# A change to a kernel

A Trainium2 kernel in Tile for eight cores. Each change is traced through the code before it is run; then its result is given, and at the end why.

## The inputs

From the reference program:

~~~python
D_MODEL = 1024
BATCH = 1
SEQ = 1024
DEPTH = 1
ATT_HEADS = 4
ATT_QK_DIM = 64
ATT_V_DIM = 2 * ATT_QK_DIM
ATT_WIDTH = ATT_HEADS * ATT_V_DIM
Q_BLOCK = 128
NEG_LOGIT = -1e30
REL_BUCKETS = 32
REL_MAX_DIST = 128
LRU_WIDTH = 512
LRU_BLOCKS = 8
LRU_BLOCK_W = LRU_WIDTH // LRU_BLOCKS
LRU_CONV = 4
LRU_C = 8.0
SC_WIDTH = 512
SC_CONV = 3
CF_WIDTH = 512
CF_CONV = 31
N_BRANCH = 4
BRANCH_WIDTH = 512
FFN_HIDDEN = -(-8 * D_MODEL // (3 * 256)) * 256
PLE_DIM = 256
EPS = 1e-6
IN_WIDTHS = (ATT_WIDTH, ATT_WIDTH, ATT_WIDTH,
             LRU_WIDTH, LRU_WIDTH,
             SC_WIDTH, SC_WIDTH, SC_WIDTH,
             CF_WIDTH, CF_WIDTH,
             N_BRANCH * D_MODEL)
IN_TOTAL = sum(IN_WIDTHS)
kernel_name = "hybrid_parallel_gated_mixers"
_first_inputs = setup_float32
_narrow_inputs = setup_float32
~~~

The reference program's inputs, by name, type and shape, before any split over the cores:

~~~text
x: bfloat16 [1, 1024, 1024]
p: bfloat16 [1, 1, 1024, 256]
rel_bias: bfloat16 [32, 4]
g_pre_mix: bfloat16 [1, 1024]
w_in: bfloat16 [1, 1024, 9216]
att_lambda: bfloat16 [1, 4, 64]
att_subnorm_g: bfloat16 [1, 128]
lru_conv_w: bfloat16 [1, 4, 512]
lru_conv_b: bfloat16 [1, 512]
lru_wa: bfloat16 [1, 8, 64, 64]
lru_ba: bfloat16 [1, 8, 64]
lru_wx: bfloat16 [1, 8, 64, 64]
lru_bx: bfloat16 [1, 8, 64]
lru_lambda: bfloat16 [1, 512]
sc_conv_w: bfloat16 [1, 3, 512]
cf_conv_w: bfloat16 [1, 31, 512]
cf_conv_b: bfloat16 [1, 512]
cf_ln_g: bfloat16 [1, 512]
cf_ln_b: bfloat16 [1, 512]
gate_b: bfloat16 [1, 4, 1024]
w_branch: bfloat16 [1, 4, 512, 1024]
w_o: bfloat16 [1, 1024, 1024]
g_post_mix: bfloat16 [1, 1024]
g_pre_ffn: bfloat16 [1, 1024]
w_ffn_in: bfloat16 [1, 1024, 5632]
w_ffn_out: bfloat16 [1, 2816, 1024]
g_post_ffn: bfloat16 [1, 1024]
w_ple_in: bfloat16 [1, 256, 1024]
g_ple: bfloat16 [1, 1024]
w_ple_gate: bfloat16 [1, 1024, 1024]
~~~

## The kernel

This version passes the check below.

~~~python
import math
from contextlib import ExitStack
import numpy as np
import concourse.bass as bass
from concourse import mybir
from concourse.libnrt import logical_to_physical_core_id
from concourse.libnrt import CoreAddress, get_dma_mask_from_physical
from concourse.masks import make_identity
A = mybir.AluOpType
AF = mybir.ActivationFunctionType
AX = mybir.AxisListType
BF = mybir.dt.bfloat16
F32 = mybir.dt.float32
GROUP = [list(range(8))]
ALL = ("core_a", "core_b", "hbm")
EPS = 1e-6
S = 1024
D = 1024
FH = 2816
EVAC = (0, 4, 1, 5, 2, 6, 3, 7)
def input_shard_spec():
    last = (None, None, ALL)
    return {
        "x": (None, ALL, None),
        "rel_bias": (None, ("core_a", "core_b")),
        "p": (None, None, ALL, None),
        "lru_conv_w": last,
        "lru_conv_b": (None, ALL),
        "lru_wa": (None, ALL, None, None),
        "lru_ba": (None, ALL, None),
        "lru_wx": (None, ALL, None, None),
        "lru_bx": (None, ALL, None),
        "lru_lambda": (None, ALL),
        "sc_conv_w": last,
        "cf_conv_w": last,
        "cf_conv_b": (None, ALL),
        "cf_ln_g": (None, ALL),
        "cf_ln_b": (None, ALL),
        "gate_b": last,
        "w_branch": (None, None, None, ALL),
    }
def bucket_table():
    m = np.arange(640)
    d = 383 - m
    n = np.maximum(d, 0)
    nf = np.maximum(n, 1).astype(np.float32)
    large = 16 + (np.log(nf / np.float32(16)) / np.float32(math.log(8.0)) * np.float32(16)).astype(np.int32)
    b = np.where(n < 16, n, np.minimum(large, 31))
    t = np.zeros((33, 640), np.float32)
    ok = d >= 0
    t[b[ok], m[ok]] += 8.0
    t[31, m[ok]] -= 8.0
    t[32, ~ok] = -1e30
    return t
def kernel(tc, ins, outs):
    nc = tc.nc
    ins = {k: v[tuple(slice(None) for _ in v.shape)] for k, v in ins.items()}
    pid = nc.partition_id()
    par_pe = nc.tensor.partition_id() % 2
    hd = pid // 2
    x = ins["x"][0]
    out = outs[0][0]
    win = ins["w_in"][0].rearrange("(k p) c -> p k c", p=128)
    table = nc.inline_tensor(bucket_table())
    def act(out, in_, func, **kw):
        return nc.scalar.activation(out=out, in_=in_, func=func, **kw)
    def stt(out, in0, scalar, in1, op0, op1, **kw):
        return nc.vector.scalar_tensor_tensor(out=out, in0=in0, scalar=scalar, in1=in1, op0=op0, op1=op1, **kw)
    def ts(out, in0, s1, op0, s2=None, op1=None, eng=None):
        e = eng or nc.vector
        if op1 is None:
            return e.tensor_scalar(out=out, in0=in0, scalar1=s1, scalar2=None, op0=op0)
        return e.tensor_scalar(out=out, in0=in0, scalar1=s1, scalar2=s2, op0=op0, op1=op1)
    def tt(out, in0, in1, op, eng=None):
        return (eng or nc.vector).tensor_tensor(out=out, in0=in0, in1=in1, op=op)
    def mm(out, lhsT, rhs, start, stop, **kw):
        return nc.tensor.matmul(out, lhsT=lhsT, rhs=rhs, start=start, stop=stop, **kw)
    PE = mybir.EngineType.PE
    KB = 1024
    with ExitStack() as top:
        cp = top.enter_context(tc.tile_pool(name="const", bufs=1))
        bp = top.enter_context(tc.tile_pool(name="big", bufs=1))
        tp = top.enter_context(tc.tile_pool(name="tmp", bufs=2))
        dp = top.enter_context(tc.tile_pool(name="dram", bufs=1, space=bass.MemoryType.DRAM))
        def at(off, shape, dt, name, **kw):
            return bp.tile(list(shape), dt, name=name, offset=off, **kw)
        xown = cp.tile([128, D], BF, name="xown")
        nc.sync.dma_start(out=xown[:], in_=x)
        ident = cp.tile([128, 128], BF, name="ident")
        make_identity(nc, ident[:])
        mhalf = cp.tile([128, 8], F32, name="mhalf")
        nc.vector.memset(mhalf[:], -0.5)
        def rsqrt(out, ss, scale, n=1, eps=EPS):
            t = tp.tile([128, n], F32, name=f"rs_t{n}")
            ts(t[:], ss, scale, A.mult, eps, A.add)
            return nc.gpsimd.tensor_tensor(out=out, in0=t[:], in1=mhalf[:, 0:n], op=A.pow)
        prm = cp.tile([45, 64], BF, name="prm")
        rows = [
            ("cf_conv_w", 31), ("lru_conv_w", 4), ("sc_conv_w", 3), ("lru_conv_b", 1), ("cf_conv_b", 1),
            ("cf_ln_g", 1), ("cf_ln_b", 1), ("lru_ba", 1), ("lru_bx", 1), ("lru_lambda", 1),
        ]
        prm2 = cp.tile([8, 128], BF, name="prm2")
        prm3 = cp.tile([21, 128], BF, name="prm3")
        tab = cp.tile([33, 640], BF, name="tab")
        rb = cp.tile([33, 1], BF, name="rb")
        nc.vector.memset(rb[:], 1.0)
        wab = cp.tile([128, 2, 128], BF, name="wab")
        nc.vector.memset(wab[:], 0.0)
        nc.scalar.dma_start(out=prm2[:], in_=ins["g_pre_mix"].rearrange("o (k p) -> (o k) p", p=128))
        nc.scalar.dma_start(out=rb[0:32, :], in_=ins["rel_bias"])
        nc.gpsimd.dma_start(out=tab[:], in_=table[:])
        r0 = 0
        idx = {}
        late = []
        for nm, n in rows:
            src = ins[nm][0] if n > 1 or nm in ("lru_ba", "lru_bx") else ins[nm]
            if r0 < 39:
                nc.gpsimd.dma_start(out=prm[r0:r0 + n, :], in_=src)
            else:
                late.append((r0, n, src))
            idx[nm] = r0
            r0 += n
        prmT = cp.tile([128, 45], F32, name="prmT")
        gpmT = cp.tile([128, 8], F32, name="gpmT")
        prm3T = cp.tile([128, 21], F32, name="prm3T")
        gate_hb = cp.tile([128, 4], F32, name="gate_hb")
        sg8 = cp.tile([128, 1], F32, name="sg8")
        nlam = cp.tile([128, 1], F32, name="nlam")
        band = cp.tile([128, 384], BF, name="band")
        hb = cp.tile([128, 8], F32, name="hb")
        alam = cp.tile([128, 4, 64], BF, name="alam")
        ebr = cp.tile([128, D], BF, name="ebr")
        MT = cp.tile([128, 8, 128], BF, name="MT")
        gpm = cp.tile([128, D], BF, name="gpm")
        gpf = cp.tile([128, D], BF, name="gpf")
        def P(nm, off=0):
            return prmT[:, idx[nm] + off:idx[nm] + off + 1]
        hT = [at((80 + 4 * a) * KB, [128, 8, 2, 128], BF, f"hT{a}") for a in range(4)]
        def H(k, h):
            return hT[k // 2][:, 4 * h:4 * h + 4, k % 2, :]
        dg2 = at(64 * KB + 1792, [128, 2, 16, 64], BF, "dg2")
        feats = {}
        gated = []
        names = ["lru_x", "lru_g", "sc_b", "sc_c", "sc_x", "cf_a", "cf_g"]
        def late_dma(**kw):
            gated.append(nc.sync.dma_start(**kw))
        def load_w(key, col, off, start=nc.sync.dma_start):
            t = at(off, [128, 8, 128], BF, f"w_{key}")
            start(out=t[:], in_=win[:, :, bass.ds(col, 128)])
            feats[key] = t
        def load_f(key):
            i = names.index(key)
            t = at((54 + i) * KB, [128, 8, 64], BF, f"w_{key}")
            gated.append(nc.sync.dma_start(out=t[:], in_=win[:, :, bass.ds(pid * 64 + 1536 + 512 * i, 64)]))
            feats[key] = t
        load_w("k", hd * 128 + 512, 48 * KB)
        load_w("q", hd * 128, 50 * KB)
        load_w("v", hd * 128 + 1024, 52 * KB)
        for r0, n, src in late:
            nc.sync.dma_start(out=prm[r0:r0 + n, :], in_=src)
        nc.sync.dma_start(out=prm3[0:4, :], in_=ins["gate_b"][0])
        nc.sync.dma_start(out=prm3[4:5, :], in_=ins["att_subnorm_g"])
        nc.sync.dma_start(out=prm3[5:13, :], in_=ins["g_pre_ffn"].rearrange("o (k p) -> (o k) p", p=128))
        nc.sync.dma_start(out=prm3[13:21, :], in_=ins["g_ple"].rearrange("o (k p) -> (o k) p", p=128))
        nc.sync.dma_start(out=alam[:].rearrange("p a b -> p (a b)"),
                          in_=ins["att_lambda"].rearrange("o a b -> o (a b)").broadcast_to([128, 256]))
        for k in ("cf_g", "cf_a", "lru_x", "lru_g"):
            load_f(k)
        for h in range(2):
            for j, nm in enumerate(("lru_wa", "lru_wx")):
                late_dma(out=wab[h * 64:(h + 1) * 64, j, h * 64:(h + 1) * 64], in_=ins[nm][0, 0])
        for k in ("sc_x", "sc_c", "sc_b"):
            load_f(k)
        cbb = cp.tile([128, 2, 64], BF, name="cbb")
        for h in range(2):
            late_dma(out=cbb[:, h, :], in_=ins["cf_conv_b"].broadcast_to([128, 64]))
        for j, b in enumerate((0, 1, 2, 3)):
            load_w(f"g{b}", pid * 128 + 5120 + 1024 * b, (96 + 2 * j) * KB, late_dma)
        wb_att = at(166 * KB, [128, 4, 128], BF, "wb_att")
        late_dma(out=wb_att[:], in_=ins["w_branch"][0, 0].rearrange("(h p) n -> p h n", p=128))
        wbs = {}
        for j, b in enumerate((1, 2, 3)):
            w = at((160 + 2 * j) * KB, [128, 8, 128], BF, f"wb{b}")
            for h in range(2):
                late_dma(
                    out=w[h * 64:(h + 1) * 64], in_=ins["w_branch"][0, b].rearrange("(r c) n -> c r n", c=64))
            wbs[b] = w
        late_dma(out=gpm[:], in_=ins["g_post_mix"].broadcast_to([128, D]))
        late_dma(out=gpf[:], in_=ins["g_post_ffn"].broadcast_to([128, D]))
        chain = []
        def wload(dst, src):
            d = nc.sync.dma_start(out=dst, in_=src)
            if len(chain) >= 3 or gated:
                tc.add_manual_dep(
                    d.ins, (chain[-3] if len(chain) >= 3 else gated[-1]).ins.name,
                    mybir.DependencyInfo(mybir.DependencyClass.Sync, mybir.DependencyReason.DATA), reason="throttle")
            chain.append(d)
        def big(src, off, name):
            k = int(src.shape[1])
            t = at(off, [128] + [int(s) for s in src.shape[1:]], BF, name)
            for a in range(0, k, 2):
                wload(t[:, a:a + 2], src[:, a:a + 2])
            return t
        wfi = ins["w_ffn_in"][0].rearrange("(k p) (two c) -> p k two c", p=128, two=2)
        def load_w1(j, off):
            cw = 512 if j < 5 else 256
            t = at(off, [128, 8, 2, cw], BF, f"w1_{j}")
            for two in range(2):
                for a in range(0, 8, 4):
                    wload(t[:, a:a + 4, two, :], wfi[:, a:a + 4, two, j * 512:j * 512 + cw])
            return t
        Y = {b: at(off * KB, [128, 8, 512], BF, f"Y{b}") for b, off in ((0, 120), (1, 128), (2, 136), (3, 144))}
        stg = cp.tile([128, 8, 16], F32, name="stg")
        ps1 = ExitStack()
        pa = ps1.enter_context(tc.tile_pool(name="psA", bufs=2, space=bass.MemoryType.PSUM))
        ps1.enter_context(tc.manual_schedule(engines={PE}))
        def mmA(shape=(128, 512), dt=F32):
            return pa.tile(list(shape), dt, name="mmA")
        def mmT(shape=(128, 512), dt=F32):
            return pa.tile(list(shape), dt, name="mmT")
        scores = ExitStack()
        psc = scores.enter_context(tc.tile_pool(name="psS", bufs=2, space=bass.MemoryType.PSUM))
        def scp_(shape=(128, 2, 512)):
            return psc.tile(list(shape), F32, name="sc")
        early = ExitStack()
        early.enter_context(tc.manual_schedule(engines={mybir.EngineType.DVE, mybir.EngineType.Activation,
                                                        mybir.EngineType.Pool}))
        def keep_clock(ps, n, w=512):
            for _ in range(n):
                mm(ps[:, 0:w], ident[:], xown[:, 0:w], True, True, skip_group_check=True)
        gather = ExitStack()
        cc = gather.enter_context(tc.collective(replica_groups=GROUP, shared_outs=[t[:] for t in hT], sems=4))
        pt2 = mmT((128, 8), BF)
        nc.tensor.transpose(pt2[:], prm2[:], ident[0:8, 0:8])
        idle = scp_((128, 512))
        keep_clock(idle, 7)
        keep_clock(idle, 1, 128)
        junk = [at((136 + h) * KB, [128, 512], BF, f"junk{h}") for h in range(2)]
        sso = [tp.tile([128, 1], F32, name=f"sso{h}") for h in range(2)]
        act(junk[0][:], xown[:, 0:512], AF.Square, accum_out=sso[0][:])
        stt(junk[1][:], xown[:, 512:1024], 1.0, xown[:, 512:1024], A.mult, A.mult, accum_out=sso[1][:])
        vo = tp.tile([128, 3], F32, name="vo")
        ts(vo[:, 0:1], sso[1][:], 1.0 / D, A.mult, EPS, A.add)
        stt(vo[:, 1:2], sso[0][:], 1.0 / D, vo[:, 0:1], A.mult, A.add)
        nc.gpsimd.tensor_tensor(out=vo[:, 2:3], in0=vo[:, 1:2], in1=mhalf[:, 0:1], op=A.pow)
        nc.vector.tensor_copy(gpmT[:], pt2[:])
        xd = cp.tile([128, 128], BF, name="xd")
        ts(xd[:], ident[:], vo[:, 2:3], A.mult)
        hown = [at(138 * KB + 512 * a, [128, 2, 128], BF, f"hown{a}") for a in range(4)]
        incs = []
        for a in range(4):
            if a:
                keep_clock(idle, 1, 128)
            for c in range(2):
                k = 2 * a + c
                pt = (mmA, mmT)[c]((128, 128))
                mm(pt[:], xown[:, k * 128:(k + 1) * 128], xd[:], True, True)
                dst, gk = hown[a][:, c, :], gpmT[:, k:k + 1]
                if c:
                    first = act(dst, pt[:], AF.Copy, scale=gk)
                else:
                    ts(dst, pt[:], gk, A.mult)
            incs.append(cc.remote_dma_broadcast_einops(
                hT[a][:].rearrange("p r k t -> p r (k t)"), hown[a][:].rearrange("p k t -> p (k t)"),
                remote_sem=cc.sems[a], repeat="R p f -> S p R f"))
        for a in range(4):
            cc.wait_inc(cc.sems[a], incs[a], acquire=[hT[a][:]])
        gather.close()
        for d in gated:
            tc.add_manual_dep(
                d.ins, first.ins.name,
                mybir.DependencyInfo(mybir.DependencyClass.Sync, mybir.DependencyReason.DATA), reason="exchange first")
        keep_clock(idle, 1)
        keep_clock(idle, 2, 128)
        rbb = at(142 * KB, [33, 128], BF, "rbb")
        nc.vector.tensor_copy(rbb[:], rb[:].broadcast_to([33, 128]))
        wv = at(140 * KB, [128, 640], BF, "wv")
        for c0, cw in ((0, 512), (512, 128)):
            pbt = mmA()
            mm(pbt[:, 0:cw], rbb[:], tab[:, c0:c0 + cw], True, True)
            nc.scalar.copy(wv[:, c0:c0 + cw], pbt[:, 0:cw])
        scr = dp.tile([128 * 640 + 640], BF, name="scr")
        nc.scalar.dma_start(out=scr[0:128 * 640].rearrange("(p f) -> p f", p=128), in_=wv[:])
        qT = at(63 * KB, [128, 512], BF, "qT")
        kT = at(61 * KB, [128, S], BF, "kT")
        V = at(64 * KB + 5888, [128, 8, 128], BF, "V")
        kps, vps = {}, {}
        def kproj(h, ks):
            if 0 in ks:
                kps[h] = mmA()
            ps = kps[h]
            for k in ks:
                mm(ps[:], feats["k"][:, k, :], H(k, h), k == 0, k == 7)
            if 7 in ks:
                nc.vector.tensor_copy(kT[:, h * 512:(h + 1) * 512], ps[:])
        def qproj(ks):
            if 0 in ks:
                kps["q"] = mmT()
            ps = kps["q"]
            for k in ks:
                v = hT[k // 2][:].rearrange("p (i two) k t -> p i two k t", two=2)
                mm(ps[:], feats["q"][:, k, :], v[:, :, bass.ds(par_pe, 1), k % 2, :], k == 0, k == 7)
            if 7 in ks:
                nc.scalar.copy(qT[:], ps[:])
        def vproj(h, ks):
            if 0 in ks:
                vps[h] = scp_()[:, 0, :].rearrange("p (j n) -> p j n", j=4) if h else mmT((128, 4, 128))[:]
            ps = vps[h]
            for j in range(4):
                for k in ks:
                    mm(ps[:, j, :], hT[k // 2][:, 4 * h + j, k % 2, :], feats["v"][:, k, :], j == 0 and k == 0, k == 7,
                       skip_group_check=True)
            if 7 in ks:
                nc.scalar.copy(V[:, h * 4:(h + 1) * 4, :], ps)
        att = {}
        sct = {}
        def qk(i):
            n = 256 * (i + 1)
            if i < 2:
                t = sct[i] = scp_()
                sc = [t[:, 0, :], t[:, 1, :]]
            else:
                sc = [scp_((128, S))[:] for _ in range(2)]
            b0 = n - 384
            for c0 in range(0, n, 512):
                cw = min(512, n - c0)
                for m in range(2):
                    mm(sc[m][:, c0:c0 + cw], qT[m * 64:(m + 1) * 64, i * 128:(i + 1) * 128],
                       kT[m * 64:(m + 1) * 64, c0:c0 + cw], True, False, skip_group_check=True)
            for c0 in range(0, n, 512):
                lo, hi = max(c0, b0, 0), min(c0 + 512, n)
                if lo >= hi:
                    continue
                for m in range(2):
                    mm(sc[m][:, lo:hi], ident[:], band[:, lo - b0:hi - b0], False, True, skip_group_check=True)
            att[i] = sc
        prs = {}
        def smax(i):
            n = 256 * (i + 1)
            sc = att[i]
            mx = tp.tile([128, 2], F32, name="mx")
            if i < 2:
                nc.vector.reduce_max(mx[:], sct[i][:, :, 0:n], axis=AX.X)
            else:
                for m in range(2):
                    nc.vector.reduce_max(mx[:, m:m + 1], sc[m][:, 0:n], axis=AX.X)
            nm = tp.tile([128, 2], F32, name="nm")
            ts(nm[:], mx[:], -0.125, A.mult)
            prs[i] = nm
        def sexp(i):
            n = 256 * (i + 1)
            sc, nm = att[i], prs[i]
            pr = []
            sm = tp.tile([128, 2], F32, name="sm")
            for m in range(2):
                pm = at((104 + 4 * m + 2 * (i % 2)) * KB, [128, S], BF, f"pm{m}_{i}")
                act(pm[:, 0:n], sc[m][:, 0:n], AF.Exp, scale=0.125, bias=nm[:, m:m + 1], accum_out=sm[:, m:m + 1])
                pr.append(pm)
            prs[i] = [pr, sm]
        def sfin(i):
            sm = prs[i][1]
            nc.vector.reciprocal(sm[:], sm[:])
            cs = [tp.tile([128, 128], BF, name=f"dm{m}") for m in range(2)]
            ts(cs[0][:], ident[:], sm[:, 0:1], A.mult)
            ts(cs[1][:], ident[:], sm[:, 1:2], A.mult, nlam[:], A.mult)
            prs[i] = [prs[i][0], cs]
        pts = {}
        def ptrans(i, engs):
            pr, cs = prs[i]
            PT = at((112 + 2 * (i % 2)) * KB, [128, 8, 128], BF, f"PT{i}")
            nch = 2 * i + 2
            for c0 in range(0, nch, 4):
                ptp = mmT((128, 4, 128))
                cn = min(4, nch - c0)
                for c in range(cn):
                    for m in range(2):
                        mm(ptp[:, c, :], pr[m][:, (c0 + c) * 128:(c0 + c + 1) * 128], cs[m][:], m == 0, m == 1)
                if engs[c0 // 4] == "v":
                    nc.vector.tensor_copy(PT[:, c0:c0 + cn, :], ptp[:, 0:cn, :])
                else:
                    nc.scalar.copy(PT[:, c0:c0 + cn, :], ptp[:, 0:cn, :])
            pts[i] = PT
        ons = {}
        yat = at(116 * KB, [128, 512], BF, "yat")
        def pv(i):
            nch = 2 * i + 2
            op = mmT((128, 128))
            for c in range(nch):
                mm(op[:], pts[i][:, c, :], V[:, c, :], c == 0, c == nch - 1)
            oj = tp.tile([128, 128], BF, name="oj")
            os_ = tp.tile([128, 1], F32, name="os_")
            act(oj[:], op[:], AF.Square, accum_out=os_[:])
            ons[i] = (op, os_)
        def norm(i):
            op, os_ = ons[i]
            orr = tp.tile([128, 1], F32, name="orr")
            rsqrt(orr[:], os_[:], 1.0 / 128)
            on = tp.tile([128, 128], BF, name="on")
            ons[i] = (op, orr, on)
        def scal(i):
            op, orr, on = ons[i]
            ts(on[:], op[:], orr[:], A.mult)
            ons[i] = on
        ots = {}
        def ot(i):
            otp = mmT((128, 128), BF)
            nc.tensor.transpose(otp[:], ons[i][:], ident[:])
            ots[i] = otp
        def scalp(i):
            ts(yat[:, i * 128:(i + 1) * 128], ots[i][:], sg8[:], A.mult)
        def proj64(key, alloc=mmA):
            ps = alloc()
            w = feats[key]
            for k in range(8):
                for h in range(2):
                    mm(ps[h * 64:(h + 1) * 64, :], w[:, k, :], H(k, h), k == 0, k == 7)
            return ps
        w2 = at(64 * KB + 13248, [128, 2, 16], F32, "w2")
        fold = at(64 * KB + 13376, [128, 64], BF, "fold")
        def pair_taps():
            nc.vector.memset(w2[:], 0.0)
            tt(fold[:], ident[:, 0:64], ident[:, 64:128], A.add)
            for h in range(2):
                own, other = slice(h * 64, h * 64 + 64), slice(64 - h * 64, 128 - h * 64)
                ts(w2[own, h, :], prmT[own, 0:31:2], 0.5, A.mult)
                ts(w2[other, h, 0:15], prmT[other, 1:30:2], 0.5, A.mult)
            for h in range(2):
                tt(dg2[:, h], fold[:].unsqueeze(1).broadcast_to([128, 16, 64]),
                   w2[:, h].unsqueeze(2).broadcast_to([128, 16, 64]), A.mult, eng=nc.gpsimd)
        def params():
            prmd = cp.tile([45, 2, 64], BF, name="prmd")
            nc.vector.tensor_copy(prmd[:, 0, :], prm[:])
            nc.vector.tensor_copy(prmd[:, 1, :], prm[:])
            pt = mmT((128, 46), BF)
            nc.tensor.transpose(pt[:, 0:45], prmd[:].rearrange("p a b -> p (a b)"), ident[0:45, 0:45])
            nc.vector.tensor_copy(prmT[:], pt[:, 0:45])
        params()
        ts(hb[:, 0:1], P("lru_ba"), 0.5, A.mult)
        ts(hb[:, 1:2], P("lru_bx"), 0.5, A.mult)
        ts(hb[:, 4:5], P("cf_ln_g"), 0.5, A.mult)
        ts(hb[:, 5:6], P("cf_ln_b"), 0.5, A.mult)
        sp = tp.tile([128, 4], F32, name="sp")
        lamv = P("lru_lambda")
        ts(sp[:, 0:1], lamv, -1.0, A.mult)
        tt(sp[:, 1:2], sp[:, 0:1], lamv, A.min)
        act(sp[:, 1:2], sp[:, 1:2], AF.Exp)
        act(sp[:, 1:2], sp[:, 1:2], AF.Ln, bias=1.0)
        ts(sp[:, 2:3], sp[:, 0:1], 0.0, A.max)
        tt(sp[:, 3:4], sp[:, 1:2], sp[:, 2:3], A.add)
        ts(hb[:, 2:3], sp[:, 3:4], 4.0, A.mult)
        ts(hb[:, 3:4], sp[:, 3:4], -4.0, A.mult)
        keep_clock(idle, 1)
        lm = at(143 * KB, [128, 2, 64], F32, "lm")
        ls = tp.tile([128, 2], F32, name="ls")
        for j in range(2):
            tt(lm[:, j], alam[:, 2 * j], alam[:, 2 * j + 1], A.mult)
        nc.vector.tensor_reduce(out=ls[:], in_=lm[:], axis=AX.X, op=A.add)
        act(ls[:], ls[:], AF.Exp)
        tt(nlam[:], ls[:, 1:2], ls[:, 0:1], A.subtract)
        ts(nlam[:], nlam[:], -0.2, A.add)
        par = pid % 2
        nc.gpsimd.dma_start(
            out=band[:],
            in_=scr[bass.ds(255 - par * 128, 128 * 639)].rearrange("(p f) -> p f", p=128)[:, 0:384],
        )
        pair_taps()
        for a in range(4):
            ks = (2 * a, 2 * a + 1)
            kproj(0, ks)
            qproj(ks)
            if a < 3:
                kproj(1, ks)
                vproj(0, ks)
                vproj(1, ks)
        kproj(1, ks)
        vproj(1, ks)
        W = [at(64 * KB + 7936 + 1088 * h, [128, 544], BF, f"W{h}") for h in range(2)]
        nc.vector.memset(W[0][0:64, 0:30], 0.0)
        nc.vector.memset(W[0][64:128, 541:544], 0.0)
        nc.vector.memset(W[1][0:64, 541:544], 0.0)
        XR = at(64 * KB + 10112, [128, 3 + 512], BF, "XR")
        nc.vector.memset(XR[0:64, 0:3], 0.0)
        qk(0)
        smax(0)
        sexp(0)
        qk(1)
        vproj(0, ks)
        smax(1)
        sexp(1)
        pt = mmT((128, 22), BF)
        nc.tensor.transpose(pt[:, 0:21], prm3[:], ident[0:21, 0:21])
        nc.vector.tensor_copy(prm3T[:], pt[:, 0:21])
        ts(sg8[:], prm3T[:, 4:5], 0.8, A.mult)
        ts(gate_hb[:], prm3T[:, 0:4], 0.5, A.mult)
        ts(prm3T[:, 13:21], prm3T[:, 13:21], 0.5 * math.sqrt(D), A.mult)
        sfin(0)
        pg_ = proj64("cf_g")
        th = tp.tile([128, 512], BF, name="th", tag="s1k", bufs=3)
        act(th[:], pg_[:], AF.Tanh, scale=0.5)
        sfin(1)
        ptrans(0, "v")
        ptrans(1, "v")
        qk(2)
        pa_ = proj64("cf_a")
        pv(0)
        pv(1)
        smax(2)
        sexp(2)
        norm(0)
        norm(1)
        stt(W[0][0:64, 30:542], th[0:64, :], 1.0, pa_[0:64, :], A.add, A.mult)
        stt(W[1][64:128, 30:542], th[64:128, :], 1.0, pa_[64:128, :], A.add, A.mult)
        scal(0)
        scal(1)
        nc.scalar.copy(W[1][64:128, 0:30], W[0][0:64, 512:542])
        nc.scalar.copy(W[0][64:128, 0:541], W[0][0:64, 1:542])
        sfin(2)
        nc.vector.tensor_copy(W[1][0:64, 0:541], W[1][64:128, 1:542])
        pl_ = proj64("lru_x")
        nc.scalar.copy(XR[:, 3:], pl_[:])
        nc.scalar.copy(XR[64:128, 0:3], XR[0:64, 512:515])
        qk(3)
        smax(3)
        ptrans(2, "aa")
        sexp(3)
        pg2 = proj64("lru_g")
        gx = tp.tile([128, 512], BF, name="gx", tag="s1k", bufs=3)
        nc.scalar.copy(gx[:], pg2[:])
        ot(0)
        ot(1)
        cvp = mmA((128, 4, 128))
        UN = at(118 * KB, [128, 8, 64], F32, "UN")
        def conv(j):
            for h in range(2):
                for t in range(16):
                    mm(cvp[:, j, h * 64:(h + 1) * 64], W[h][:, j * 128 + 2 * t:j * 128 + 2 * t + 128],
                       dg2[:, h, t, :], t == 0, t == 15)
        XC = at(64 * KB + 12224, [128, 512], BF, "XC")
        xa = [tp.tile([128, 512], F32, name=f"xa{a}", tag="s2k") for a in range(2)]
        ts(xa[0][:], XR[:, 0:512], prmT[:, 31:32], A.mult, P("lru_conv_b"), A.add)
        stt(xa[1][:], XR[:, 1:513], prmT[:, 32:33], xa[0][:], A.mult, A.add)
        conv(0)
        pv(2)
        scalp(0)
        scalp(1)
        stt(xa[0][:], XR[:, 2:514], prmT[:, 33:34], xa[1][:], A.mult, A.add)
        sfin(3)
        stt(XC[:], XR[:, 3:515], prmT[:, 34:35], xa[0][:], A.mult, A.add)
        g2 = tp.tile([128, 512], F32, name="g2", tag="s2k")
        act(g2[:], gx[:], AF.Square)
        norm(2)
        ts(g2[:], g2[:], 0.044715, A.mult, 1.0, A.add)
        tt(g2[:], g2[:], gx[:], A.mult)
        scal(2)
        gel = at(117 * KB, [128, 512], BF, "gel")
        act(gel[:], g2[:], AF.Tanh, scale=math.sqrt(2.0 / math.pi))
        conv(1)
        conv(2)
        ptrans(3, "va")
        MT3 = at(110 * KB, [128, 8, 128], BF, "MT3")
        exch = ExitStack()
        cx = exch.enter_context(
            tc.collective(replica_groups=GROUP, shared_outs=[Y[b][:] for b in range(4)] + [stg[:], MT[:], MT3[:]],
                          sems=7))
        def send(i, dst, mine):
            inc = cx.remote_dma_broadcast_einops(dst, mine, remote_sem=cx.sems[i], repeat="R p f -> S p R f")
            cx.wait_inc(cx.sems[i], inc, acquire=[dst])
        def alltoall(i, dst, src):
            inc = cx.remote_dma_broadcast_einops(
                dst[:], src[:].rearrange("p (s f) -> p s f", s=8), remote_sem=cx.sems[i],
                rearrange="R p S f -> S p R f")
            cx.wait_inc(cx.sems[i], inc, acquire=[dst[:]])
        stt(gel[:], gel[:], 1.0, gx[:], A.add, A.mult)
        conv(3)
        ot(2)
        scalp(2)
        pv(3)
        scores.close()
        pgp = ps1.enter_context(
            tc.tile_pool(name="psG", bufs=4, space=bass.MemoryType.PSUM, reuse_waits="tile"))
        def mmG(shape=(128, 512), dt=F32):
            return pgp.tile(list(shape), dt, name="mmG")
        CX = at(64 * KB + 11168, [128, 2 + 512], BF, "CX")
        nc.vector.memset(CX[0:64, 0:2], 0.0)
        tt(UN[:].rearrange("p (j h) c -> p j h c", h=2), cvp[:].rearrange("p j (h c) -> p j h c", h=2),
           cbb[:].unsqueeze(1).broadcast_to([128, 4, 2, 64]), A.add)
        norm(3)
        rp = mmG()
        mm(rp[:], wab[:, 0, :], XC[:], True, True)
        ip = mmG()
        mm(ip[:], wab[:, 1, :], XC[:], True, True)
        thr = at(167 * KB, [128, 512], F32, "thr")
        act(thr[:], rp[:], AF.Tanh, scale=0.5, bias=hb[:, 0:1])
        sq = tp.tile([128, 8, 64], F32, name="sq", tag="s2k")
        act(sq[:], UN[:], AF.Square)
        st = cp.tile([128, 2, 8], F32, name="st")
        nc.vector.tensor_reduce(out=st[:, 0, :], in_=UN[:], axis=AX.X, op=A.add)
        scal(3)
        nc.vector.tensor_reduce(out=st[:, 1, :], in_=sq[:], axis=AX.X, op=A.add)
        send(4, stg[:], st[:].rearrange("p a b -> p (a b)"))
        thi = at(169 * KB, [128, 512], F32, "thi")
        act(thi[:], ip[:], AF.Tanh, scale=0.5, bias=hb[:, 1:2])
        tq = at(171 * KB, [128, 512], F32, "tq")
        act(tq[:], thr[:], AF.Tanh, scale=hb[:, 2:3], bias=hb[:, 2:3])
        av = at(173 * KB, [128, 512], F32, "av")
        act(av[:], thr[:], AF.Exp, scale=hb[:, 3:4], bias=hb[:, 3:4])
        a2 = tp.tile([128, 512], F32, name="a2", tag="s2k")
        stt(thi[:], thi[:], 1.0, XC[:], A.add, A.mult)
        tt(a2[:], av[:], av[:], A.mult)
        stt(tq[:], a2[:], 1.0, tq[:], A.add, A.mult)
        px_ = proj64("sc_x", mmG)
        ot(3)
        scalp(3)
        send(0, Y[0][:], yat[:])
        cxs = tp.tile([128, 512], BF, name="cxs", tag="s1k", bufs=3)
        nc.scalar.copy(cxs[:], px_[:])
        pc_ = proj64("sc_c", mmG)
        tt(CX[:, 2:], pc_[:], cxs[:], A.mult)
        nc.scalar.copy(CX[64:128, 0:2], CX[0:64, 512:514])
        pb_ = proj64("sc_b", mmG)
        scb = tp.tile([128, 512], BF, name="scb", tag="s1k", bufs=3)
        nc.scalar.copy(scb[:], pb_[:])
        wo = big(ins["w_o"][0].rearrange("(k p) c -> p k c", p=128), 0, "wo")
        w1 = [load_w1(j, off * KB) for j, off in enumerate((16, 32))]
        pn = at(108 * KB, [128, 256], BF, "pn")
        wload(pn[:], ins["p"][0, 0])
        wpi = at(104 * KB, [128, 2, D], BF, "wpi")
        wload(wpi[:], ins["w_ple_in"][0].rearrange("(k p) c -> p k c", p=128))
        tot = tp.tile([128, 16], F32, name="tot")
        nc.vector.tensor_reduce(out=tot[:], in_=stg[:].rearrange("p r f -> p f r"), axis=AX.X, op=A.add)
        mean = tp.tile([128, 8], F32, name="mean")
        ts(mean[:], tot[:, 0:8], 1.0 / 512, A.mult)
        m2 = tp.tile([128, 8], F32, name="m2")
        tt(m2[:], mean[:], mean[:], A.mult)
        var = tp.tile([128, 8], F32, name="var")
        stt(var[:], tot[:, 8:16], 1.0 / 512, m2[:], A.mult, A.subtract)
        rsd = tp.tile([128, 8], F32, name="rsd")
        ts(var[:], var[:], 0.0, A.max)
        rsqrt(rsd[:], var[:], 1.0, n=8)
        UC = tp.tile([128, 8, 64], F32, name="UC", tag="s2k")
        tt(UC[:], UN[:], mean[:].unsqueeze(2).broadcast_to([128, 8, 64]), A.subtract)
        UB = tp.tile([128, 8, 64], BF, name="UB", tag="s1k", bufs=3)
        tt(UB[:], UC[:], rsd[:].unsqueeze(2).broadcast_to([128, 8, 64]), A.mult)
        mu_ = tp.tile([128, 512], F32, name="mu_", tag="s2k")
        act(mu_[:], tq[:], AF.Sqrt, scale=0.25)
        tt(thi[:], thi[:], mu_[:], A.mult)
        hs = at(175 * KB, [128, 512], F32, "hs")
        car = cp.tile([128, 1], F32, name="car")
        nc.vector.tensor_tensor_scan(out=hs[0:64, :], data0=av[0:64, :], data1=thi[0:64, :], initial=0.0,
                                     op0=A.mult, op1=A.add)
        nc.vector.tensor_copy(car[64:128, :], hs[0:64, 511:512])
        nc.vector.tensor_tensor_scan(out=hs[64:128, :], data0=av[64:128, :], data1=thi[64:128, :],
                                     initial=car[64:128, :], op0=A.mult, op1=A.add)
        ylru = at(177 * KB, [128, 512], BF, "ylru")
        stt(ylru[:], hs[:], 0.5, gel[:], A.mult, A.mult)
        send(1, Y[1][:], ylru[:])
        GT = at(152 * KB, [128, 4, S], BF, "GT")
        def gate(b, hs=(0, 1)):
            for h in hs:
                ps = mmG()
                for k in range(8):
                    mm(ps[:], feats[f"g{b}"][:, k, :], H(k, h), k == 0, k == 7)
                act(GT[:, b, h * 512:(h + 1) * 512], ps[:], AF.Tanh, scale=0.5, bias=gate_hb[:, b:b + 1])
        M = at(175 * KB, [128, S], BF, "M")
        M3 = at(173 * KB, [128, S], BF, "M3")
        macc = [at(off * KB, [128, 512], F32, f"macc{h}") for h, off in ((0, 167), (1, 171))]
        def branch(b, bi):
            pss = [mmA(), mmA()] if bi % 2 else [mmT(), mmT()]
            if b:
                for r in range(8):
                    for h in range(2):
                        mm(pss[h][:], wbs[b][h * 64:(h + 1) * 64, r, :], Y[b][h * 64:(h + 1) * 64, r, :],
                           r == 0, r == 7)
            else:
                for h in range(2):
                    ov = pss[h][:].rearrange("p (i two f) -> p i two f", two=2, f=128)
                    for r in range(8):
                        mm(ov[:, :, r % 2, :], wb_att[:, r // 2, :],
                           Y[0][:, r, h * 256:(h + 1) * 256].rearrange("p (i f) -> p i f", f=128),
                           r == 0, r >= 6, skip_group_check=True)
            tbs = []
            for h in range(2):
                g = GT[:, b, h * 512:(h + 1) * 512]
                if bi == 0:
                    stt(macc[h][:], g, 1.0, pss[h][:], A.add, A.mult)
                elif bi == 3:
                    stt(M3[:, h * 512:(h + 1) * 512], g, 1.0, pss[h][:], A.add, A.mult)
                else:
                    tb_ = tp.tile([128, 512], F32, name="tb_", tag="s2k")
                    stt(tb_[:], g, 1.0, pss[h][:], A.add, A.mult)
                    tbs.append(tb_)
            for h, tb_ in enumerate(tbs):
                dst = M[:, h * 512:(h + 1) * 512] if bi == 2 else macc[h][:]
                tt(dst, macc[h][:], tb_[:], A.add)
        gate(0)
        ysc = at(178 * KB, [128, 512], BF, "ysc")
        sa = [tp.tile([128, 512], F32, name=f"sa{a}", tag="s2k") for a in range(2)]
        ts(sa[0][:], CX[:, 0:512], prmT[:, 35:36], A.mult)
        stt(sa[1][:], CX[:, 1:513], prmT[:, 36:37], sa[0][:], A.mult, A.add)
        stt(sa[0][:], CX[:, 2:514], prmT[:, 37:38], sa[1][:], A.mult, A.add)
        tt(ysc[:], sa[0][:], scb[:], A.mult)
        send(2, Y[2][:], ysc[:])
        up_ = mmG((128, 4, 128), BF)
        for j in range(4):
            nc.tensor.transpose(up_[:, j, :], UB[:, 2 * j:2 * j + 2, :].rearrange("p a b -> p (a b)"), ident[:])
        gate(1)
        upf = up_[:].rearrange("p a b -> p (a b)")
        th2 = tp.tile([128, 512], BF, name="th2", tag="s1k", bufs=3)
        act(th2[:], upf, AF.Tanh, scale=hb[:, 4:5], bias=hb[:, 5:6])
        s2 = tp.tile([128, 512], BF, name="s2", tag="s1k", bufs=3)
        ts(s2[:], upf, hb[:, 4:5], A.mult, hb[:, 5:6], A.add)
        ycf = at(179 * KB, [128, 512], BF, "ycf")
        stt(ycf[:], th2[:], 1.0, s2[:], A.add, A.mult)
        send(3, Y[3][:], ycf[:])
        pT = at(109 * KB, [128, 2, 128], BF, "pT")
        ptt = mmG((128, 2, 128), BF)
        for c in range(2):
            nc.tensor.transpose(ptt[:, c, :], pn[:, c * 128:(c + 1) * 128], ident[:])
        nc.vector.tensor_copy(pT[:], ptt[:])
        branch(0, 0)
        gate(2)
        branch(1, 1)
        gate(3, (0,))
        branch(2, 2)
        alltoall(5, MT, M)
        gate(3, (1,))
        branch(3, 3)
        alltoall(6, MT3, M3)
        exch.close()
        seen = cp.tile([128, 1], BF, name="seen")
        arrived = nc.gpsimd.tensor_copy(seen[:], MT3[:, 0, 0:1])
        early.close()
        for h in range(2):
            ps = mmG()
            for k in range(2):
                mm(ps[:], pT[:, k, :], wpi[:, k, h * 512:(h + 1) * 512], k == 0, k == 1)
            act(ebr[:, h * 512:(h + 1) * 512], ps[:], AF.Copy, scale=0.5)
        ps1.close()
        w1 += [load_w1(j + 2, off * KB) for j, off in enumerate((48, 64))]
        pb = top.enter_context(
            tc.tile_pool(name="psB", bufs=6, space=bass.MemoryType.PSUM, reuse_waits="tile"))
        top.enter_context(tc.manual_schedule(engines={PE}))
        def bank(shape=(128, 512), dt=F32):
            return pb.tile(list(shape), dt, name="mmB")
        def acc(h):
            return pb.tile([128, 512], F32, name=f"acc{h}", bufs=1)
        def sl(h):
            return slice(h * 512, (h + 1) * 512)
        def transpose_base(base):
            psts = []
            for c0 in range(0, 8, 4):
                pst = bank((128, 4, 128))
                for c in range(4):
                    k = c0 + c
                    mm(pst[:, c, :], base[:, k * 128:(k + 1) * 128], ident[:], c == 0, False, skip_group_check=True)
                psts.append(pst)
            return psts
        def residual_T(dst, psts, upd, dr, gcol, between=()):
            for c0 in range(0, 8, 4):
                pst = psts[c0 // 4]
                for c in range(4):
                    k = c0 + c
                    mm(pst[:, c, :], upd[:, k * 128:(k + 1) * 128], dr[:], False, c == 3, skip_group_check=True)
                for c in range(4):
                    k = c0 + c
                    gk = prm3T[:, gcol + k:gcol + k + 1]
                    if c0:
                        act(dst[:, k, :], pst[:, c, :], AF.Copy, scale=gk)
                    else:
                        if c < len(between):
                            between[c]()
                        ts(dst[:, k, :], pst[:, c, :], gk, A.mult)
        def square_sum(src):
            o = tp.tile([128, 1], F32, name="sqs", bufs=4)
            j = tp.tile([128, 512], BF, name="j2", tag="s1k", bufs=3)
            act(j[:], src, AF.Square, accum_out=o[:])
            return o
        def dot(a, b):
            o = tp.tile([128, 1], F32, name="dots", bufs=4)
            j = tp.tile([128, 512], BF, name="j2", tag="s1k", bufs=3)
            stt(j[:], a, 1.0, b, A.mult, A.mult, accum_out=o[:])
            return o
        def small(name, n=1):
            return cp.tile([128, n], F32, name=name)
        base1 = transpose_base(xown)
        Yp = [acc(h) for h in range(2)]
        yg = at(167 * KB, [128, D], BF, "yg")
        q1 = []
        for h in range(2):
            for r in range(8):
                mm(Yp[h][:], MT[:, r, :], wo[:, r, sl(h)], r == 0, False)
        gated = len(chain)
        for h in range(2):
            for r in range(8):
                mm(Yp[h][:], MT3[:, r, :], wo[:, r, sl(h)], False, r == 7)
            q1.append(square_sum(Yp[h][:]))
        w1 += [load_w1(j + 2, off * KB) for j, off in ((2, 80), (3, 96))]
        wfo = ins["w_ffn_out"][0].rearrange("(k p) c -> p k c", p=128)
        wf2 = [big(wfo[:, 0:8], 104 * KB, "wf2a"), big(wfo[:, 8:16], 120 * KB, "wf2b")]
        wf2.append(big(wfo[:, 16:22], 0, "wf2c"))
        wpg = big(ins["w_ple_gate"][0].rearrange("(k p) c -> p k c", p=128), 136 * KB, "wpg")
        for d in chain[gated:gated + 3]:
            tc.add_manual_dep(
                d.ins, arrived.ins.name,
                mybir.DependencyInfo(mybir.DependencyClass.Sync, mybir.DependencyReason.DATA), reason="exchange first")
        idle2 = bank()
        keep_clock(idle2, 6)
        v1 = small("v1", 2)
        ts(v1[:, 0:1], q1[0][:], 1.0 / D, A.mult, 4 * EPS, A.add)
        tt(yg[:, sl(0)], Yp[0][:], gpm[:, sl(0)], A.mult)
        stt(v1[:, 1:2], q1[1][:], 1.0 / D, v1[:, 0:1], A.mult, A.add)
        r1 = small("r1")
        nc.gpsimd.tensor_tensor(out=r1[:], in0=v1[:, 1:2], in1=mhalf[:, 0:1], op=A.pow)
        tt(yg[:, sl(1)], Yp[1][:], gpm[:, sl(1)], A.mult)
        h2T = at(169 * KB, [128, 8, 128], BF, "h2T")
        dr1 = tp.tile([128, 128], BF, name="dr")
        ts(dr1[:], ident[:], r1[:], A.mult)
        residual_T(h2T, base1, yg, dr1, 5)
        x1 = at(160 * KB, [128, D], F32, "x1")
        x1b = at(164 * KB, [128, D], BF, "x1b")
        for h in range(2):
            stt(x1[:, sl(h)], yg[:, sl(h)], r1[:], xown[:, sl(h)], A.mult, A.add)
        q2 = [square_sum(x1[:, sl(h)]) for h in range(2)]
        ss1 = small("ss1")
        tt(ss1[:], q2[0][:], q2[1][:], A.add)
        nc.vector.tensor_copy(x1b[:], x1[:])
        r2 = small("r2", 4)
        rsqrt(r2[:, 0:1], ss1[:], 1.0 / D)
        ts(r2[:, 1:2], r2[:, 0:1], 0.5, A.mult)
        tt(r2[:, 2:3], r2[:, 0:1], r2[:, 1:2], A.mult)
        tt(r2[:, 3:4], r2[:, 2:3], r2[:, 2:3], A.mult)
        ts(r2[:, 3:4], r2[:, 3:4], 1.0 / D, A.mult)
        AT = at(152 * KB, [128, 22, 128], BF, "AT")
        acs = {}
        def ffn_in(j):
            cw = 512 if j < 5 else 256
            pgt = bank()
            for k in EVAC:
                mm(pgt[:, 0:cw], h2T[:, k, :], w1[j][:, k, 0, :], k == 0, k == 7)
            put = bank()
            for k in range(8):
                mm(put[:, 0:cw], h2T[:, k, :], w1[j][:, k, 1, :], k == 0, k == 7)
            th = tp.tile([128, 512], F32, name="fth", tag="s2k")
            act(th[:, 0:cw], pgt[:, 0:cw], AF.Tanh, scale=r2[:, 1:2])
            t1 = at((171 + 2 * (j % 2)) * KB, [128, 512], F32, f"ft1_{j}")
            stt(t1[:, 0:cw], th[:, 0:cw], 1.0, pgt[:, 0:cw], A.add, A.mult)
            ac = at((175 + j % 2) * KB, [128, 512], BF, f"fac{j}")
            tt(ac[:, 0:cw], t1[:, 0:cw], put[:, 0:cw], A.mult)
            acs[j] = ac
        def ffn_t(j):
            cw = 512 if j < 5 else 256
            ptt = bank((128, 4, 128), BF)
            for c in range(cw // 128):
                nc.tensor.transpose(ptt[:, c, :], acs[j][:, c * 128:(c + 1) * 128], ident[:])
            nc.scalar.copy(AT[:, j * 4:j * 4 + cw // 128, :], ptt[:, 0:cw // 128, :])
        Fp = [acc(h) for h in range(2)]
        def ffn_out(h, ks):
            for k in ks:
                mm(Fp[h][:], AT[:, k, :], wf2[k // 8][:, k % 8, sl(h)], k == 0, k == 21)
        for j in range(6):
            ffn_in(j)
            if j:
                ffn_t(j - 1)
        ffn_out(0, range(0, 14))
        ffn_t(5)
        ffn_out(0, range(14, 22))
        base2 = transpose_base(x1b)
        ffn_out(1, range(22))
        idle3 = bank()
        keep_clock(idle3, 6)
        fg = at(48 * KB, [128, D], BF, "fg")
        top.enter_context(tc.manual_schedule(engines={mybir.EngineType.DVE, mybir.EngineType.Activation}))
        v2 = small("v2", 2)
        qf = [square_sum(Fp[0][:])]
        ts(v2[:, 0:1], qf[0][:], r2[:, 3:4], A.mult, EPS, A.add)
        tt(fg[:, sl(0)], Fp[0][:], gpf[:, sl(0)], A.mult)
        d2 = [dot(fg[:, sl(0)], x1[:, sl(0)])]
        qg = [square_sum(fg[:, sl(0)])]
        dd = small("dd")
        ts(dd[:], d2[0][:], 2.0, A.mult)
        sse = small("sse")
        ts(sse[:], ss1[:], D * EPS, A.add)
        qf.append(square_sum(Fp[1][:]))
        stt(v2[:, 1:2], qf[1][:], r2[:, 3:4], v2[:, 0:1], A.mult, A.add)
        rp2 = small("rp2")
        nc.gpsimd.tensor_tensor(out=rp2[:], in0=v2[:, 1:2], in1=mhalf[:, 0:1], op=A.pow)
        tt(fg[:, sl(1)], Fp[1][:], gpf[:, sl(1)], A.mult)
        dr2 = tp.tile([128, 128], BF, name="dr")
        ts(dr2[:], ident[:], rp2[:], A.mult, r2[:, 2:3], A.mult)
        d2.append(dot(fg[:, sl(1)], x1[:, sl(1)]))
        qg.append(square_sum(fg[:, sl(1)]))
        rf = small("rf")
        tt(rf[:], rp2[:], r2[:, 2:3], A.mult)
        v3 = small("v3", 4)
        r3 = small("r3")
        chain3 = [
            lambda: stt(v3[:, 0:1], d2[1][:], 2.0, dd[:], A.mult, A.add),
            lambda: stt(v3[:, 1:2], qg[1][:], qg[0][:], rf[:], A.add, A.mult),
            lambda: stt(v3[:, 2:3], v3[:, 1:2], v3[:, 0:1], rf[:], A.add, A.mult),
            lambda: ts(v3[:, 3:4], v3[:, 2:3], sse[:], A.add, D * EPS, A.max),
        ]
        h3T = at(50 * KB, [128, 8, 128], BF, "h3T")
        residual_T(h3T, base2, fg, dr2, 13, chain3)
        nc.gpsimd.tensor_tensor(out=r3[:], in0=v3[:, 3:4], in1=mhalf[:, 0:1], op=A.pow)
        x2 = at(52 * KB, [128, D], F32, "x2")
        cols = [slice(a, b) for a, b in ((0, 256), (256, 512), (512, 768), (768, 1024))]
        og = [at(16 * KB + 16 * c.start, [128, 8, c.stop - c.start], BF, f"og{q}") for q, c in enumerate(cols)]
        own = [at(56 * KB + 2 * c.start, [128, c.stop - c.start], BF, f"own{q}") for q, c in enumerate(cols)]
        for q, qs in enumerate(cols):
            cw = qs.stop - qs.start
            pz = bank()
            for k in EVAC:
                mm(pz[:, 0:cw], h3T[:, k, :], wpg[:, k, qs], k == 0, k == 7)
            stt(x2[:, qs], fg[:, qs], rf[:], x1[:, qs], A.mult, A.add)
            th = tp.tile([128, 512], F32, name="fth", tag="s2k")
            act(th[:, 0:cw], pz[:, 0:cw], AF.Tanh, scale=r3[:])
            t1 = at((171 + 2 * (q % 2)) * KB, [128, 256], F32, f"gt1_{q}")
            stt(t1[:, 0:cw], th[:, 0:cw], 1.0, ebr[:, qs], A.add, A.mult)
            tt(own[q][:], t1[:, 0:cw], x2[:, qs], A.add)
        with tc.collective(replica_groups=GROUP, shared_outs=[o[:] for o in og], sems=4,
                           alternate_barrier_sems=True) as cc:
            for arm in tc.SwitchCoreId([mybir.EngineType.Pool], n=128):
                rank = arm.logical % 8
                if rank:
                    root = logical_to_physical_core_id(arm.logical - rank, arm.node_id_4)
                    to = CoreAddress.from_physical(root)
                    mask = get_dma_mask_from_physical(arm.pa.phys, root)
                    for q in range(4):
                        cc.remote_dma(og[q][:, rank, :], own[q][:], remote_sem=cc.sems[q], pid=to.pnc,
                                      routing_id=to.rid, dma_engine_mask=mask)
                else:
                    cc.wait_entry_barrier(synchronizes=[])
                    n = 0
                    for r in range(1, 8):
                        peer = logical_to_physical_core_id(arm.logical + r, arm.node_id_4)
                        n += bin(get_dma_mask_from_physical(peer, arm.pa.phys)).count("1")
                    for q in range(4):
                        cc.wait_inc(cc.sems[q], n, acquire=[og[q][:]])
        o3 = out.rearrange("(t p) d -> p t d", p=128)
        with tc.If(pid == 0):
            for q in range(4):
                qs = cols[q]
                nc.sync.dma_start(out=o3[:, 0, qs], in_=own[q][:])
                nc.sync.dma_start(out=o3[:, 1:8, qs], in_=og[q][:, 1:8, :])
~~~

## The check

Each version is built for the chip and then run in the instruction-level simulator with its race detector on. The run must end, and the outputs must be finite and agree with the reference within bounds. A version can fail by a data race, a semaphore race, a deadlock, NaN or inf, wrong values, a read of memory that it has not written, or a refusal by the build. The simulator fills memory that was never written with NaN and refuses most reads of bytes that still belong to an earlier tile. Tile gives a tile its slot at its first write; tiles of one tag take their slots in the order in which the code first writes them, while other ready work may be reordered; a deadlock over slots is found when the kernel is built.

## Change 1, to the kernel above

~~~diff
--- before.py
+++ after.py
@@ -114,7 +114,7 @@
         late = []
         for nm, n in rows:
             src = ins[nm][0] if n > 1 or nm in ("lru_ba", "lru_bx") else ins[nm]
-            if r0 < 39:
+            if r0 < 38:
                 nc.gpsimd.dma_start(out=prm[r0:r0 + n, :], in_=src)
             else:
                 late.append((r0, n, src))
@@ -230,11 +230,11 @@
                 mm(ps[:, 0:w], ident[:], xown[:, 0:w], True, True, skip_group_check=True)
         gather = ExitStack()
         cc = gather.enter_context(tc.collective(replica_groups=GROUP, shared_outs=[t[:] for t in hT], sems=4))
+        idle = scp_((128, 512))
+        mm(idle[:], ident[:], xown[:, bass.ds(par_pe * 512, 512)], True, True, skip_group_check=True)
         pt2 = mmT((128, 8), BF)
         nc.tensor.transpose(pt2[:], prm2[:], ident[0:8, 0:8])
-        idle = scp_((128, 512))
-        keep_clock(idle, 7)
-        keep_clock(idle, 1, 128)
+        keep_clock(idle, 5)
         junk = [at((136 + h) * KB, [128, 512], BF, f"junk{h}") for h in range(2)]
         sso = [tp.tile([128, 1], F32, name=f"sso{h}") for h in range(2)]
         act(junk[0][:], xown[:, 0:512], AF.Square, accum_out=sso[0][:])
@@ -431,39 +431,40 @@
             prmd = cp.tile([45, 2, 64], BF, name="prmd")
             nc.vector.tensor_copy(prmd[:, 0, :], prm[:])
             nc.vector.tensor_copy(prmd[:, 1, :], prm[:])
-            pt = mmT((128, 46), BF)
+            pt = psc.tile([128, 46], BF, name="sc")
             nc.tensor.transpose(pt[:, 0:45], prmd[:].rearrange("p a b -> p (a b)"), ident[0:45, 0:45])
             nc.vector.tensor_copy(prmT[:], pt[:, 0:45])
-        params()
-        ts(hb[:, 0:1], P("lru_ba"), 0.5, A.mult)
-        ts(hb[:, 1:2], P("lru_bx"), 0.5, A.mult)
-        ts(hb[:, 4:5], P("cf_ln_g"), 0.5, A.mult)
-        ts(hb[:, 5:6], P("cf_ln_b"), 0.5, A.mult)
-        sp = tp.tile([128, 4], F32, name="sp")
-        lamv = P("lru_lambda")
-        ts(sp[:, 0:1], lamv, -1.0, A.mult)
-        tt(sp[:, 1:2], sp[:, 0:1], lamv, A.min)
-        act(sp[:, 1:2], sp[:, 1:2], AF.Exp)
-        act(sp[:, 1:2], sp[:, 1:2], AF.Ln, bias=1.0)
-        ts(sp[:, 2:3], sp[:, 0:1], 0.0, A.max)
-        tt(sp[:, 3:4], sp[:, 1:2], sp[:, 2:3], A.add)
-        ts(hb[:, 2:3], sp[:, 3:4], 4.0, A.mult)
-        ts(hb[:, 3:4], sp[:, 3:4], -4.0, A.mult)
+        def constants():
+            params()
+            ts(hb[:, 0:1], P("lru_ba"), 0.5, A.mult)
+            ts(hb[:, 1:2], P("lru_bx"), 0.5, A.mult)
+            ts(hb[:, 4:5], P("cf_ln_g"), 0.5, A.mult)
+            ts(hb[:, 5:6], P("cf_ln_b"), 0.5, A.mult)
+            sp = tp.tile([128, 4], F32, name="sp")
+            lamv = P("lru_lambda")
+            ts(sp[:, 0:1], lamv, -1.0, A.mult)
+            tt(sp[:, 1:2], sp[:, 0:1], lamv, A.min)
+            act(sp[:, 1:2], sp[:, 1:2], AF.Exp)
+            act(sp[:, 1:2], sp[:, 1:2], AF.Ln, bias=1.0)
+            ts(sp[:, 2:3], sp[:, 0:1], 0.0, A.max)
+            tt(sp[:, 3:4], sp[:, 1:2], sp[:, 2:3], A.add)
+            ts(hb[:, 2:3], sp[:, 3:4], 4.0, A.mult)
+            ts(hb[:, 3:4], sp[:, 3:4], -4.0, A.mult)
+            lm = at(143 * KB, [128, 2, 64], F32, "lm")
+            ls = tp.tile([128, 2], F32, name="ls")
+            for j in range(2):
+                tt(lm[:, j], alam[:, 2 * j], alam[:, 2 * j + 1], A.mult)
+            nc.vector.tensor_reduce(out=ls[:], in_=lm[:], axis=AX.X, op=A.add)
+            act(ls[:], ls[:], AF.Exp)
+            tt(nlam[:], ls[:, 1:2], ls[:, 0:1], A.subtract)
+            ts(nlam[:], nlam[:], -0.2, A.add)
+            par = pid % 2
+            nc.gpsimd.dma_start(
+                out=band[:],
+                in_=scr[bass.ds(255 - par * 128, 128 * 639)].rearrange("(p f) -> p f", p=128)[:, 0:384],
+            )
+            pair_taps()
         keep_clock(idle, 1)
-        lm = at(143 * KB, [128, 2, 64], F32, "lm")
-        ls = tp.tile([128, 2], F32, name="ls")
-        for j in range(2):
-            tt(lm[:, j], alam[:, 2 * j], alam[:, 2 * j + 1], A.mult)
-        nc.vector.tensor_reduce(out=ls[:], in_=lm[:], axis=AX.X, op=A.add)
-        act(ls[:], ls[:], AF.Exp)
-        tt(nlam[:], ls[:, 1:2], ls[:, 0:1], A.subtract)
-        ts(nlam[:], nlam[:], -0.2, A.add)
-        par = pid % 2
-        nc.gpsimd.dma_start(
-            out=band[:],
-            in_=scr[bass.ds(255 - par * 128, 128 * 639)].rearrange("(p f) -> p f", p=128)[:, 0:384],
-        )
-        pair_taps()
         for a in range(4):
             ks = (2 * a, 2 * a + 1)
             kproj(0, ks)
@@ -472,6 +473,8 @@
                 kproj(1, ks)
                 vproj(0, ks)
                 vproj(1, ks)
+            if a == 0:
+                constants()
         kproj(1, ks)
         vproj(1, ks)
         W = [at(64 * KB + 7936 + 1088 * h, [128, 544], BF, f"W{h}") for h in range(2)]
~~~

### Trace

**Step 1. Hunks in order.**
- `if r0 < 39` becomes `if r0 < 38`: it moves parameter rows of `prm` between the Pool queue and the `late` list on the SP queue.
- The `idle` block: `idle` (PSUM tag `sc`) is now written before `pt2` (tag `mmT`), first by a matmul whose moving operand is `xown[:, bass.ds(par_pe * 512, 512)]`. The seven wide and one narrow warming matmuls become five wide ones.
- `params()`: `pt` moves from tag `mmT` of pool `psA` to `psc.tile([128, 46], BF, name="sc")`.
- The parameter arithmetic, lambda arithmetic, `band` DMA and `pair_taps()` go into `constants()`. `keep_clock(idle, 1)` remains, now directly before the projection loop.
- The loop calls `constants()` when `a == 0`.

**Step 2. Parameter rows.** The starts are `cf_conv_w` 0, `lru_conv_w` 31, `sc_conv_w` 35, `lru_conv_b` 38, `cf_conv_b` 39, then 40 to 44. With 38, rows 0 to 37 go through Pool. The row at 38 fails the test and enters `late` as `(38, 1, ins["lru_conv_b"])`. `idx[nm] = r0` still runs for it.

Is row 38 written before it is read? `for r0, n, src in late: nc.sync.dma_start(out=prm[r0:r0 + n, :], in_=src)` writes `prm[38:39]`. It is traced before `params()` reads `prm[:]`, so Tile derives the wait. These DMAs are not in the `gated` list. All 45 rows are covered once.

**Step 3. The new matmul.** Is the dynamic operand legal and in range? `par_pe = nc.tensor.partition_id() % 2` is 0 or 1, held for the engine that issues the matmul. The columns are 0..511 or 512..1023 of the 1024 in `xown`. The byte start is 0 or 1024 past the tile, aligned for bf16. The same value already indexes a moving operand in `qproj` through `bass.ds(par_pe, 1)`.

Output is 128 × 512 fp32, one 2 KiB bank, as the Trainium skill requires of one matmul. `ident` and `xown` are both written earlier. No instruction reads `idle`, so its contents reach no result. The operand is legal on both parities.

**Step 4. Moving `idle` before `pt2`.** `idle` takes `sc`, `pt2` takes `mmT`: different pools. The order of first writes within each tag is not altered by this swap. `idle` was the first `sc` tile and still is; `pt2` was the first `mmT` tile and still is. The transpose reads `prm2`, from the ACT-queue DMA, with the same derived wait. Fewer warming matmuls only change time.

**Step 5. Tag `mmT` without the parameter tile.** Two slots. The order is now `pt2`, four exchange tiles, `kps["q"]`, `vps[0]`, then the `prm3` transpose's `pt`. At a = 0, `kps["q"]` and `vps[0]` hold both slots until k = 7. A third `mmT` allocation inside the loop would wait for matmuls queued behind it.

Does `constants()` make one? Its only PSUM tile is `psc.tile(..., name="sc")`, so it does not. Tag `mmA` is likewise full with `kps[0]` and `kps[1]`, and `constants()` takes none.

**Step 6. Tag `sc` by hand.** Two slots, each of two banks, since tiles of one tag share slots of the largest size. `psA` needs 2 + 2 banks and `psS` 2 × 2, so eight in all, unchanged.
- Slot 0: `idle`, first written by the new matmul.
- Slot 1: `vps[1]`, first written in `vproj(1, (0, 1))` at a = 0.
- Third: `pt`. Both slots have been handed out, so one must be free.

Does `idle` still have a user after this point? Its accesses are the opening matmuls, the narrow ones between exchange pieces, `keep_clock(idle, 1)` and `keep_clock(idle, 2, 128)` before `rbb`, and the last `keep_clock(idle, 1)`. That last call stands before `for a in range(4)`. The later `idle2` and `idle3` are other tiles. So `idle` frees slot 0 before the transpose needs it; PE is in program order and nothing waits backwards. Had that `keep_clock` followed the loop, this would have been a cycle, but the line is above it.
- Fourth: `qk(0)`. `pt` is released after `nc.vector.tensor_copy(prmT[:], pt[:, 0:45])`, which depends on nothing later.
- Fifth: `qk(1)`. `vps[1]` is released after its `nc.scalar.copy(V...)`, issued by `vproj(1, ks)` after the loop and before `qk(0)`.

No slot cycle appears.

**Step 7. Open accumulations across the transpose.** The Trainium skill says a transpose with 1- or 2-byte output clears the `has_written` bits of its bank. Which groups are open at the end of a = 0? `kps[0]`, `kps[1]`, `kps["q"]`, `vps[0]`, `vps[1]`. The first four are in `psA` banks. `vps[1]` is in slot 1, while `pt` is in slot 0: another bank. So the a = 1, 2, 3 matmuls still add to their sums. The `pt` output is 45 columns of 2-byte elements, an odd count; the skill says the half-word after the last is zeroed, and the tile has 46 columns, so that half-word is its own.

**Step 8. Cross-engine order.** PE now waits after a = 0 for the `prmd` copies. DVE is in program order: exchange scalings, the `rbb` copy, then `prmd`. Do any of these need PE work from a ≥ 1? `kproj` copies only when 7 is in `ks`, that is a = 3, traced later. The `prmd` copies need only `prm`. ACT runs the `wv` copies, then `Exp`, `Ln`, `Exp`; the inputs of both `Exp` come from DVE, and `Ln` reads what the first `Exp` wrote. Pool issues `band` after the `scr` store, which needs `wv` and not the loop. The waits point backwards in trace order.

**Step 9. Names and readers moved.** `par`, `sp`, `lamv`, `lm` and `ls` become locals. After the block `par` is not read; `par_pe` is separate. The others have no later reader. `alam`, `scr`, `nlam`, `hb`, `w2`, `fold`, `dg2` are defined outside and only written through slices.

First readers: `band` in `qk(0)`, `nlam` in `sfin(0)`, `hb` at the `thr` activations, `dg2` in `conv(0)`, `prmT` in the `xa` taps. All come after the loop, so every one has its writer traced first. The later `pt = mmT((128, 22), BF)` is its own binding.

**Step 10. Fixed offsets.** `lm` occupies 143 KiB to 143.5 KiB; `rbb` ends at 142.25 KiB and `wv` at 141.25 KiB. `Y2` at 136 to 144 KiB comes with the later exchange. `dg2` spans 64 KiB + 1792 to + 5888, where `V` starts. `w2` and `fold` end at 64 KiB + 13504. Moving these writes into a = 0 meets no overlapping live tile: `kT` is 61 to 63 KiB, `qT` 63 to 64 KiB, `hT` starts at 80 KiB.

**Step 11. Weighing.** No fault was followed to an end. The riskiest new access is the parameter transpose into tag `sc` in the middle of the projections; it is closed by `keep_clock(idle, 1)` standing before the loop, so that `idle` gives up its slot while `vps[1]` keeps the other. The register-offset operand is the remaining small doubt, bounded by `% 2`. The forecast is that the version passes.

Verdict before the run: it passes the check (chance of passing: 90 in 100).

### Result

The version passed the check.

## Why change 1 passed

A near version deadlocked:

~~~text
concourse.bass_interp.DeadlockException: Deadlock detected!
Tile mmT_346 (needed by I-347, InstMatmult from kernel.py::435) is waiting for a slot of tag 'mmT' (without tag= or offset=, a tile's tag is its name) of pool 'psA' (bufs=2); all of that tag's slots are held by mmT_319, mmT_325.
If the tiles on a line above must be live at the same time, raise bufs= for their tag or give some of them another tag.
Core 0, ins I-348, InstTensorCopy from kernel.py::436 deadlocked waiting for instruction I-347, InstMatmult from kernel.py::435 to complete in instruction I-348
[cut]
~~~

From that version to this one:

~~~diff
--- before.py
+++ after.py
@@ -432,5 +432,5 @@
             nc.vector.tensor_copy(prmd[:, 0, :], prm[:])
             nc.vector.tensor_copy(prmd[:, 1, :], prm[:])
-            pt = mmT((128, 46), BF)
+            pt = psc.tile([128, 46], BF, name="sc")
             nc.tensor.transpose(pt[:, 0:45], prmd[:].rearrange("p a b -> p (a b)"), ident[0:45, 0:45])
             nc.vector.tensor_copy(prmT[:], pt[:, 0:45])
~~~

The place most exposed is the parameter transpose, which PE now issues between the first and second trips of the projection loop. PE is under `tc.manual_schedule(engines={PE})`, so it keeps the written order.

At that point `kps["q"]` and `vps[0]` hold both `mmT` slots. The first is freed only after its k = 7 matmul in the a = 3 trip, the second only after `vproj(0, ks)` behind `qk(1)`. Both stand behind the transpose on PE.

The near version wrote `pt = mmT((128, 46), BF)` there. Its message has mmT_346 waiting for a slot of tag `mmT` while mmT_319 and mmT_325 hold both; these are those two projection tiles, since tiles of one tag are first written in the order of the code and `kps["q"]` and `vps[0]` are the last two `mmT` tiles before the transpose. I-348, the copy out of `pt`, waits on I-347.

The passing line, `pt = psc.tile([128, 46], BF, name="sc")`, draws on tag `sc`. There `vps[1]` holds one slot, and `idle` has its last matmul in `keep_clock(idle, 1)` before the loop, so the other comes free.

The rule is from the message and the code: a new tile needs a slot whose last user does not queue behind it. The bank also matters: the transpose clears `has_written` bits (Trainium skill, PSUM page), and no open sum shares the bank of `pt`.

On a chip. No chip run of this version is shown, and a pass in the simulator leaves that open.

The trace in hindsight. Step 6 decided it, with step 5 setting out the same `mmT` shortage that the near version ran into; step 7 rightly closed the cleared bits.

Step 9 is false in two places. "All come after the loop": `prmT` is first read inside `constants()`, by `P("lru_ba")`, and `nlam` by `ts(nlam[:], nlam[:], -0.2, A.add)`; both reads follow their writers. "only written through slices": `alam` and `scr` are only read there, and `w2` and `fold` are read by `pair_taps()` too. Neither alters the conclusion.

The pass settles, for the simulator, the doubt in step 11 about the register-offset operand.

To carry over. When PSUM work moves between trips of a loop whose accumulations stay open, list which tiles hold every slot of its tag there, and check that one is freed by work ahead of it on the in-order engine. For a transpose, check also that no open sum shares its bank.
